# A change to a kernel

A Trainium2 kernel in Tile. Each change is traced through the code before it is run; then its result is given, and at the end why.

## The inputs

From the reference program:

~~~python
D_MODEL = 1024
BATCH = 1
SEQ = 1024
DEPTH = 2
CTX_LEN = 256
GRID_W = 64
N_MIXERS = 3
MIXER_POOL = 0
MIXER_ATTN = 1
MIXER_RET = 2
POOL_WINDOWS = (2, 4, 8, 16)
POOL_GROUP = D_MODEL // 4
ATTN_HEADS = 8
ATTN_KV_HEADS = 2
ATTN_HEAD_DIM = D_MODEL // ATTN_HEADS
ATTN_GROUP = ATTN_HEADS // ATTN_KV_HEADS
Q_BLOCK = 128
ROPE_THETA = 10000.0
RET_HEADS = 4
RET_DK = D_MODEL // RET_HEADS
RET_DV = 2 * D_MODEL // RET_HEADS
RET_CHUNK = 128
D_FF = 2816
CONV_WIDTH = 3
EPS = 1e-6
kernel_name = 'hybrid_pool_gqa_retention_convffn_dit'
_drawn_inputs = setup_inputs
def setup_inputs(seed: int = 0) -> dict:
    key = jax.random.key(seed)
    ks = jax.random.split(key, 22)
    n_pool, n_attn, n_ret = _layer_counts()
    d = D_MODEL
    def nrm(k, shape):
        return jax.random.normal(k, shape, jnp.float32)
    def w(k, shape, fan_in, gain=1.0):
        return nrm(k, shape) * (gain * fan_in ** -0.5)
    def ones_noise(k, shape):
        return 1.0 + 0.05 * nrm(k, shape)
    decay_base = jnp.asarray(np.log(2.0 ** (5 + np.arange(RET_HEADS)) - 1.0).astype(np.float32))
    return {
        'x': nrm(ks[0], (BATCH, SEQ, d)),
        'c': nrm(ks[1], (BATCH, d)),
        'ctx': nrm(ks[2], (BATCH, CTX_LEN, d)),
        'c_ctx': nrm(ks[3], (d,)),
        'ada_w': w(ks[4], (DEPTH, d, 6 * d), d, 0.5),
        'ada_b': 0.01 * nrm(ks[5], (DEPTH, 6 * d)),
        'norm_w': ones_noise(ks[6], (DEPTH, 2, d)),
        'pool_w': w(ks[7], (n_pool, 4, POOL_GROUP, POOL_GROUP), POOL_GROUP),
        'pool_b': 0.01 * nrm(ks[8], (n_pool, d)),
        'pool_scale': ones_noise(ks[9], (n_pool, d)),
        'attn_w_qkv': w(ks[10], (n_attn, d, (ATTN_HEADS + 2 * ATTN_KV_HEADS) * ATTN_HEAD_DIM), d),
        'attn_q_gain': ones_noise(ks[11], (n_attn, ATTN_HEAD_DIM)),
        'attn_k_gain': ones_noise(ks[12], (n_attn, ATTN_HEAD_DIM)),
        'attn_w_o': w(ks[13], (n_attn, ATTN_HEADS * ATTN_HEAD_DIM, d), ATTN_HEADS * ATTN_HEAD_DIM),
        'ret_w_in': w(ks[14], (n_ret, d, 2 * RET_HEADS * RET_DK + 2 * RET_HEADS * RET_DV), d),
        'ret_decay_logit': decay_base[None, None, :] + 0.1 * nrm(ks[15], (n_ret, 2, RET_HEADS)),
        'ret_gn_w': ones_noise(ks[16], (n_ret, RET_HEADS * RET_DV)),
        'ret_w_out': w(ks[17], (n_ret, RET_HEADS * RET_DV, d), RET_HEADS * RET_DV),
        'ffn_w_up': w(ks[18], (DEPTH, d, 2 * D_FF), d),
        'ffn_conv_w': w(ks[19], (DEPTH, CONV_WIDTH, 2 * D_FF), CONV_WIDTH),
        'ffn_conv_b': 0.01 * nrm(ks[20], (DEPTH, 2 * D_FF)),
        'ffn_w_down': w(ks[21], (DEPTH, D_FF, d), D_FF),
    }
def setup_inputs(seed=0):
    import zlib
    import numpy as np
    out = dict(_drawn_inputs(seed))
    spreads = {}
    factors = {'ctx': 8.0,
     'c_ctx': 3.441,
     'ada_b': 3.839,
     'pool_b': 8.0,
     'pool_scale': 3.914,
     'attn_q_gain': 8.0,
     'attn_k_gain': 8.0,
     'ffn_conv_b': 8.0}
    for name, (base, spread) in spreads.items():
        noise = np.random.default_rng([zlib.crc32(name.encode()), seed]).standard_normal(out[name].shape)
        drawn = base * np.exp(spread * noise) if base else spread * noise
        out[name] = __import__('jax').numpy.asarray(drawn.astype(out[name].dtype))
    for name, factor in factors.items():
        out[name] = (out[name] * factor).astype(out[name].dtype)
    return out
~~~

## The kernel

This version passes the check below. Parts that the changes do not touch are left out, as marked.

~~~python
from contextlib import ExitStack
import numpy as np
import concourse.bass as bass
import concourse.tile as tile
from concourse import mybir
from concourse.masks import make_identity
from concourse._compat import with_exitstack
F32 = mybir.dt.float32
F32R = mybir.dt.float32r
AF = mybir.ActivationFunctionType
ALU = mybir.AluOpType
AX = mybir.AxisListType
PSUM = bass.MemoryType.PSUM
DRAM = bass.MemoryType.DRAM
P = 128
D = 1024
KT = D // P
LAT = 1024
CTX = 256
TOK = LAT + CTX
NT = TOK // P
NLT = LAT // P
# ... lines 23 to 28 left out
GRID_W = 64
ROPE_THETA = 10000.0
WINDOWS = (2, 4, 8, 16)
SEGS = ((0, LAT), (LAT, CTX))
HEAP = 216
TM = 176
CH0 = ((0, 512), (512, 512), (1024, 256))
BAND = sum(P + w - 1 for w in WINDOWS)
# ... lines 37 to 41 left out
def _rope_table():
    pos = np.arange(LAT)
    axis = HD // 2
    inv = np.float32(ROPE_THETA) ** (-np.arange(0, axis, 2, dtype=np.float32) / np.float32(axis))
    row = (pos // GRID_W).astype(np.float32)[:, None] * inv
    col = (pos % GRID_W).astype(np.float32)[:, None] * inv
    t = np.concatenate([np.cos(row), np.cos(col), np.sin(row), np.sin(col)], axis=1)
    return np.ascontiguousarray(t.astype(np.float32))
def _band_table():
    t = np.zeros((P, BAND + EDGE), np.float32)
    p = np.arange(P)[:, None]
    o = BAND
    for g, w in enumerate(WINDOWS):
# ... lines 55 to 66 left out
def backbone(ctx: ExitStack, tc: tile.TileContext, io, out: bass.AP, dbg=None):
    nc = tc.nc
    x_in = io["x"].rearrange("b s d -> (b s) d")
    ctx_in = io["ctx"].rearrange("b s d -> (b s) d")
    ada_w = io["ada_w"]
    dram = ctx.enter_context(tc.tile_pool(name="dram", bufs=1, space=DRAM))
    x2_d = dram.tile([LAT, D], F32, name="x2_d")
    row_d = dram.tile([4, D], F32, name="row_d")
    nc.alloc_sbuf_tensor("arena", [P, HEAP * 256], F32)
    arena0 = nc.sbuf_base - HEAP * 1024
    cp = ctx.enter_context(tc.tile_pool(name="const", bufs=1))
    pp = ctx.enter_context(tc.tile_pool(name="psum", bufs=1, space=PSUM))
    ident = cp.tile([P, P], F32, name="ident")
    ones = cp.tile([P, 2, 32], F32, name="ones")
    c_t = cp.tile([P, KT, 32], F32, name="c_t")
    cols = cp.tile([P, 160], F32, name="cols")
# ... lines 83 to 89 stand in the diff
    hs = cp.tile([P, 4, 4, 8], F32, name="hs")
    stt = cp.tile([P, 8, 4], F32, name="stt")
    placed = {}
    psum = pp.tile([P, 8 * 512], F32, name="psum")
    def at(kb, *shape, r=False):
        n, o = int(np.prod(shape)), int(round(kb * 1024))
        key = o, n, r
        if key not in placed:
            placed[key] = nc.alloc_sbuf_tensor_at(
                f"a{o}_{n}{'r' if r else ''}", [P, n], F32R if r else F32, offset=arena0 + o).ap()
        v = placed[key]
        if len(shape) == 2:
            v = v.rearrange("p (a b) -> p a b", b=shape[1])
        elif len(shape) == 3:
            v = v.rearrange("p (a b c) -> p a b c", b=shape[1], c=shape[2])
        return v
    class Ring:
        def __init__(self, items):
            self.items, self.n = list(items), 0
        def __call__(self):
            self.n += 1
            return self.items[(self.n - 1) % len(self.items)]
    def bank(b):
        return psum[:, b * 512 : (b + 1) * 512]
    tm_lat, tm_ctx = at(TM, NLT, D), at(TM + 4 * NLT, NT - NLT, D)
# ... lines 115 to 119 left out
    make_identity(nc, ident)
# ... lines 121 to 124 left out
    def split(hi, lo, src, lo_eng=None):
        nc.scalar.copy(hi, src)
        (lo_eng or nc.gpsimd).tensor_tensor(out=lo, in0=src, in1=hi.bitcast(F32), op=ALU.subtract)
    def mm3(ps, lh, ll, rh, rl, first, last):
        nc.tensor.matmul(ps, lh, rh, start=first, stop=False)
        nc.tensor.matmul(ps, lh, rl, start=False, stop=False)
        nc.tensor.matmul(ps, ll, rh, start=False, stop=last)
    def rstd_a(ss, n_mean, m, r):
        nc.vector.tensor_scalar(out=m, in0=ss, scalar1=1.0 / n_mean, scalar2=EPS, op0=ALU.mult, op1=ALU.add)
        nc.scalar.activation(r, m, AF.Sqrt)
    def rstd_b(m, r, t):
        nc.vector.reciprocal(r, r)
        nc.vector.scalar_tensor_tensor(out=t, in0=m, scalar=-0.5, in1=r, op0=ALU.mult, op1=ALU.mult)
        nc.vector.tensor_tensor(out=t, in0=t, in1=r, op=ALU.mult)
        nc.vector.scalar_tensor_tensor(out=r, in0=t, scalar=1.5, in1=r, op0=ALU.add, op1=ALU.mult)
# ... lines 140 to 170 stand in the diff
        nc.sync.dma_start(tm(i), src)
        if i == 2:
            nc.sync.dma_start(bands[0], io["band"][:, 0:BAND])
            nc.sync.dma_start(edges, io["band"][:, BAND : BAND + EDGE])
        if i == 4:
            nc.sync.dma_start(rcc[0:8], io["c"].rearrange("b (k p) -> (b k) p", p=P))
            nc.sync.dma_start(rcc[8:16], io["c_ctx"].rearrange("(k p) -> k p", p=P))
    def rows_load():
        nc.sync.dma_start(r0[0:48], ada_b_rows(io, 0))
        nc.sync.dma_start(r0[48:80], io["norm_w"].rearrange("l s (k p) -> (l s k) p", p=P))
        nc.sync.dma_start(r0[80:88], io["pool_b"].rearrange("l (k p) -> (l k) p", p=P))
        nc.sync.dma_start(r0[88:96], io["pool_scale"].rearrange("l (k p) -> (l k) p", p=P))
    def rows_load2():
        nc.sync.dma_start(r1[0:48], ada_b_rows(io, 1))
        for l in range(2):
            nc.sync.dma_start(rc[2 * l][0:88], io["ffn_conv_w"][l, 0:2].rearrange("t (k p) -> (t k) p", p=P))
            nc.sync.dma_start(rc[2 * l + 1][0:44], io["ffn_conv_w"][l, 2].rearrange("(k p) -> k p", p=P))
            nc.sync.dma_start(rc[2 * l + 1][44:88], io["ffn_conv_b"][l].rearrange("(k p) -> k p", p=P))
        nc.sync.dma_start(gain[:, 0], io["attn_q_gain"].partition_broadcast(P).rearrange("p a b -> p (a b)"))
        nc.sync.dma_start(gain[:, 1], io["attn_k_gain"].partition_broadcast(P).rearrange("p a b -> p (a b)"))
    loads, loaded, used = [], {}, set()
    units0 = (1, 2, 0, 4, 3, 5)
    tenant = {}
    def queue(key, kb, fn):
        loads.append((tenant.get(kb), fn))
        tenant[kb] = key
    def pump(key=None):
        used.add(key)
        while loads and loads[0][0] in used:
            loads.pop(0)[1]()
    def queue_ada(n, kb):
        def fn():
# ... lines 203 to 212 stand in the diff
            nc.sync.dma_start(pwr[:, g], io["pool_w"][0, g].rearrange("(k p) c -> p k c", p=P))
    adab = [cols[:, 16:64], cols[:, 112:160]]
    normw = cols[:, 64:96].rearrange("p (l s k) -> p l s k", l=2, s=2)
    poolb = cols[:, 96:104]
    poolscale = cols[:, 104:112]
    def rows_in(src, a, b):
        pt, n = one(), b - a
        nc.tensor.transpose(pt[:, 0:n], src[0:n], ident[0:n, 0:n])
        nc.vector.tensor_copy(cols[:, a:b], pt[:, 0:n])
    def silu_c():
        nc.scalar.activation(c_t[:, :, 0], cols[:, 0:8], AF.Silu)
        nc.scalar.activation(c_t[:, :, 1], cols[:, 8:16], AF.Silu)
    def rows_in2():
        pt = bank(6)
        nc.tensor.transpose(pt[:, 0:48], r1[0:48], ident[0:48, 0:48])
        nc.vector.tensor_copy(cols[:, 112:160], pt[:, 0:48])
        for l in range(2):
            pt = bank(6)
            nc.tensor.transpose(pt[:, 0:88], rc[2 * l][0:88], ident[0:88, 0:88])
            nc.tensor.transpose(pt[:, 88:176], rc[2 * l + 1][0:88], ident[0:88, 0:88])
            nc.vector.tensor_copy(conv[l], pt[:, 0:176].rearrange("p (t k) -> p t k", t=4))
    def to_row(src, n, r, ps, stg):
        nc.tensor.transpose(ps[0 : n * KT, 0:P], src, ident)
        nc.vector.tensor_copy(stg[0 : n * KT], ps[0 : n * KT, 0:P])
        nc.sync.dma_start(row_d[r : r + n].rearrange("s (k p) -> (s k) p", p=P), stg[0 : n * KT])
    def row_in(dst, r):
        nc.sync.dma_start(dst, row_d[r : r + 1].partition_broadcast(P).rearrange("p a b -> p (a b)"))
    def ada_mm(n):
        wt, k, ps = loaded.pop(n), n % KT, bank(7)[:, 0:256]
        for j in range(4):
            nc.tensor.matmul(
# ... lines 244 to 255 stand in the diff
                out=mod[:, 0, u, s].rearrange("p (j b) -> p b j", b=2), in0=ptv[:, :, :, s], in1=bias, op=ALU.add)
    def scale_cols(l, sub, streams):
        for s in range(streams):
            m = mod[:, l, 3 * sub + 1, s]
            nc.vector.scalar_tensor_tensor(
                out=m, in0=m, scalar=1.0, in1=normw[:, l, sub], op0=ALU.add, op1=ALU.mult)
    ss, mm_, rs, tt_ = (st[:, q, 0:NT] for q in range(4))
    def square(i, out_, on_act):
        if on_act:
            nc.scalar.activation(out_, tm(i), AF.Square, accum_out=ss[:, i : i + 1])
        else:
            nc.vector.scalar_tensor_tensor(
                out=out_, in0=tm(i), scalar=1.0, in1=tm(i), op0=ALU.mult, op1=ALU.mult, accum_out=ss[:, i : i + 1])
# ... lines 269 to 274 stand in the diff
            for g, w in enumerate(WINDOWS):
                n = w // 2 if v == 1 else w // 2 - 1
                q = BOFF[g] + (w // 2 - 1 if v == 1 else P)
                if n:
                    nc.gpsimd.tensor_copy(bands[v][:, q : q + n], edges[:, o : o + n])
                o += n
    def scale_band(i):
        v = 1 if i in (0, NLT) else 2 if i in (NLT - 1, NT - 1) else 0
        nc.vector.tensor_scalar(out=scaled[i], in0=bands[v], scalar1=rs[:, i : i + 1], scalar2=1.0,
                                op0=ALU.mult, op1=ALU.mult)
    def window(kt, o, n):
        g = kt // 2
        w = WINDOWS[g]
        so, sn = next((a, m) for a, m in SEGS if a <= o < a + m)
        tiles = list(range(o // P, (o + n) // P))
        tiles += [i for i in (tiles[0] - 1, tiles[-1] + 1) if so <= i * P < so + sn]
        parts = []
        for i in tiles:
            first = i * P - w // 2 + 1
            a, b = max(first, o), min(i * P + P + w // 2, o + n)
            if a < b:
                parts.append((i, a, b, BOFF[g] - first))
        ps = one()
        nc.tensor.matmul(ps[:, 0:n], zero[:, 0:P], zero[:, 0:n], start=True, stop=False)
        for q, (i, a, b, sh) in enumerate(parts):
            nc.tensor.matmul(ps[:, a - o : b - o], tm(i, kt * P, (kt + 1) * P), scaled[i][:, a + sh : b + sh],
                             start=False, stop=q == len(parts) - 1)
        hi, lo = (d[:, o : o + n] for d in dts[kt])
        split(hi, lo, ps[:, 0:n], nc.vector)
    def fold_scale(s, kt):
        g, b = divmod(kt, 2)
        hi, lo, a = pwl[s][0][:, g, b], pwl[s][1][:, g, b], mod[:, 0, 1, s, kt : kt + 1]
# ... lines 307 to 324 stand in the diff
        for g in range(4):
            for b in range(2):
                hi, lo = (d[:, i * P : (i + 1) * P] for d in dts[2 * g + b])
                mm3(ps[:, g * 256 : (g + 1) * 256], hi, lo, pwl[s][0][:, g, b], pwl[s][1][:, g, b], b == 0, b == 1)
        mixps[i] = ps
    mixps = {}
    def mix_out(i, eng):
# ... lines 332 to 338 stand in the diff
                k2 = slice(2 * g, 2 * g + 2)
# ... lines 340 to 356 stand in the diff
        square(i, xh2[i], True)
# ... lines 358 to 411 stand in the diff
    hfr = Ring(at(152 + 2 * q, 512) for q in range(4))
    last = NJ - 1
    T3 = 0.648
    def ps_up(half, o, n):
        a = half * LAT + o if o < LAT else 2 * LAT + half * CTX + o - LAT
        return psum[:, a : a + n]
    class Ffn:
        def __init__(self, l, h, chunks, segs, raws, wups, wdns, ctx_fold, g_slots, cs, smalls):
            self.l, self.h, self.chunks, self.segs = l, h, chunks, segs
            self.T = sum(n for _, n in chunks)
            self.raws, self.wups, self.wdns, self.ctx_fold = raws, wups, wdns, ctx_fold
            self.g_slots, self.cs, self.small = g_slots, cs, smalls
            self.w_up = io["ffn_w_up"][l].rearrange("(k p) f -> p k f", p=P)
            self.raw, self.wd, self.g, self.c = {}, {}, {}, {}
            self.all_steps = [(half, o, n, k) for half in range(2) for o, n in chunks for k in range(KT)]
        def load(self, j, part, slot=None):
            wt = self.raws() if slot is None else slot
            if part < 2:
                c = part * DFF + j * P
# ... lines 431 to 433 left out
            self.raw[j, part] = wt
        def split_up(self, j, half):
            split(*self.wups[half], self.raw.pop((j, half)).rearrange("p (k f) -> p k f", k=KT))
        def fold(self, j):
            wt = self.raw[j, 2]
            if self.ctx_fold is not None:
                nc.gpsimd.tensor_tensor(out=self.ctx_fold, in0=wt, in1=self.g2[1], op=ALU.mult)
            nc.gpsimd.tensor_tensor(out=wt, in0=wt, in1=self.g2[0], op=ALU.mult)
        def split_down(self, j, slot=None):
            sl = slot or self.wdns()
            split(*sl[0], self.raw.pop((j, 2)))
# ... lines 445 to 451 left out
        def unit(self, j, i, half):
            gh, gl = self.g[j]
            wh, wl = self.wd[j][int(i >= NLT)]
            ps = self.small()
            c = half * 512
            mm3(ps, gh[:, i * P : (i + 1) * P], gl[:, i * P : (i + 1) * P], wh[:, c : c + 512], wl[:, c : c + 512],
                True, True)
            y = tm(i, c, c + 512)
            nc.vector.tensor_tensor(out=y, in0=y, in1=ps, op=ALU.add)
        def ident(self, j, half, a, b):
# ... lines 462 to 464 left out
        def taps(self, j, half, a, b):
# ... lines 466 to 468 left out
            def tap(t, lo, hi, d):
                nc.vector.scalar_tensor_tensor(
                    out=c[:, lo:hi], in0=ps_up(half, lo + d, hi - lo), scalar=cv[:, t, f : f + 1],
                    in1=c[:, lo:hi], op0=ALU.mult, op1=ALU.add)
# ... lines 473 to 475 left out
        def gate(self, j, a, b):
            c0, c1 = (c[:, a:b] for c in self.cs)
            nc.vector.tensor_tensor(out=c0, in0=c0, in1=c1, op=ALU.mult)
            gh, gl = self.g[j]
            split(gh[:, a:b], gl[:, a:b], c0, nc.vector)
        def conv_all(self, j, half):
            for so, sn in self.segs:
                self.ident(j, half, so, so + sn)
# ... lines 484 to 495 left out
        def block(self, j, steps, acts, units, lag):
            done = 0
            for si, s in enumerate(steps):
# ... lines 499 to 505 left out
        def steady(self, j, steps, units, lag, pops, side, single):
# ... lines 507 to 509 left out
            def add(si, fn):
                acts.setdefault(si, []).append(fn)
            add(0, lambda: self.load(j + 1, 0))
            if j:
                add(6, lambda: self.split_up(j, 1))
            add(mid, lambda: [self.load(j + 1, p) for p in (1, 2)])
            add(mid + 2, lambda: self.fold(j))
            if not single:
                add(mid + 5, lambda: self.split_down(j))
            used = 1 + max(si for si, st_ in enumerate(steps) if st_[0] == 0)
            add(max(mid + 8, used), lambda: self.split_up(j + 1, 0))
            def conv_a():
                ops = self.conv_all(j, 0)
                gap = max(1, (n - mid - 4) // (len(ops) + 1))
                for q, op in enumerate(ops):
                    add(mid + 1 + gap * (q + 1), op)
                add(mid + 2 + gap * len(ops), lambda: self.silu(0, self.T))
            if j:
                add(mid - 1, conv_a)
            for p in pops:
                add(p, lambda: side and side.pop(0)())
# ... lines 531 to 536 left out
    def hl(kb, *shape):
        n = int(np.prod(shape)) / 256
        return at(kb, *shape, r=True), at(kb + n, *shape, r=True)
    f0 = Ffn(0, h2, CH0, SEGS, raw, (hl(80, KT, P), hl(88, KT, P)), Ring([(hl(96, D), hl(104, D))]), at(156, D),
             Ring([hl(112, TOK)]), (at(122, TOK), at(127, TOK)), Ring(bank(b) for b in (5, 6, 7)))
    def play(pe, acts):
        acts = sorted(acts, key=lambda a: a[0])
# ... lines 544 to 561 left out
    def conv_acts(f, j, half, a, b, t):
        tp_ = f.taps(j, half, a, b)
        r = [(t, lambda: f.ident(j, half, a, b)), (t + 0.7, tp_[0]), (t + 1.3, tp_[1])]
        if half == 0:
            r.append((t + 2.0, lambda: f.silu(a, b)))
        return r
    co, ce = LAT, 511
    f0.g[0] = f0.g_slots()
    def queue_ffn(j, part, kb):
        queue((j, part, 0), kb, lambda: f0.load(j, part, at(kb, D)))
    for p in range(2):
        queue_ffn(0, p, raw_kb[p])
    for n in range(5 * KT, 6 * KT):
# ... lines 575 to 583 stand in the diff
        for i in range(NT):
            nc.sync.dma_start(dbg[0, i * P : (i + 1) * P], tm(i))
    turn_no = [0]
    def turn_h2(o, n, kt, banks):
        pt = banks()
        a = o // P
        for q in range(n // P):
            nc.tensor.transpose(pt[:, q * P : (q + 1) * P], xh2[a + q][:, kt * P : (kt + 1) * P], ident)
        s = 0 if o < LAT else 1
        sc, sh = mod[:, 0, 4, s, kt : kt + 1], mod[:, 0, 3, s, kt : kt + 1]
        hi, lo = (h[:, kt] for h in h2[o])
        f = hfr()[:, 0:n]
        nc.vector.tensor_scalar(out=f, in0=pt[:, 0:n], scalar1=sc, scalar2=sh, op0=ALU.mult, op1=ALU.add)
        nc.scalar.activation(hi, pt[:, 0:n], AF.Identity, scale=sc, bias=sh)
# ... lines 598 to 616 stand in the diff
    ada5 = [(0.5, lambda k=k: ada_last(k)) for k in range(KT)]
    order = ups(f0, 0, 0) + ups(f0, 1, 0) + ups(f0, 0, 512) + ups(f0, 0, co) + ups(f0, 1, 512) + ups(f0, 1, co)
    pe = turns[:3]
    for n, item in enumerate(order):
# ... lines 621 to 627 stand in the diff
    acts += [(33, lambda: f0.split_up(1, 0)), (35, lambda: f0.fold(0)), (37, lambda: f0.split_down(0))]
    acts += conv_acts(f0, 0, 1, ce, LAT, 38) + conv_acts(f0, 0, 1, co, TOK, 41)
    acts += [(41.5, lambda: f0.gate(0, 0, LAT)), (43.5, lambda: f0.gate(0, LAT, TOK))]
    play(pe, acts)
    rows = {2: 2, 5: 3}
    accs = [at(132 + 4 * s, D) for s in range(2)]
    arow = [at(140 + 4 * q, D) for q in range(2)]
    ada_list = [(u, k) for u in range(6) for k in range(KT)]
    side = []
    def ada_load(n):
        if n < len(ada_list):
            u, k = ada_list[n]
            nc.sync.dma_start(arow[n % 2], ada_w[1, k * P : (k + 1) * P, u * D : (u + 1) * D])
    def ada_op(n):
# ... lines 642 to 644 left out
        for s in range(streams):
            acc = accs[s if streams == 2 else u % 2]
            def op(s=s, acc=acc):
                cc, wt = c_t[:, k, s : s + 1], arow[n % 2]
                if k == 0:
                    nc.vector.tensor_scalar(out=acc, in0=wt, scalar1=cc, scalar2=None, op0=ALU.mult)
                else:
                    nc.vector.scalar_tensor_tensor(out=acc, in0=wt, scalar=cc, in1=acc, op0=ALU.mult, op1=ALU.add)
                if s == streams - 1:
                    ada_load(n + 2)
            ops.append(op)
# ... lines 656 to 658 left out
    def ada_reduce(u, streams):
        av = [accs[s if streams == 2 else u % 2] for s in range(streams)]
        row = av[0][:, 0:256]
        bias = adab[1][:, u * 8 : u * 8 + 8].rearrange("p (j b) -> p b j", b=2)
        def add_up():
            ps = f0.small()[:, 0:256]
            for s, acc in enumerate(av):
                for j in range(4):
                    nc.tensor.matmul(
                        ps[32 * j : 32 * j + 32], ones[:, s], acc[:, j * 256 : (j + 1) * 256],
                        start=s == 0, stop=s == streams - 1, tile_position=(0, 32 * j))
            nc.vector.tensor_copy(row, ps)
        def turn():
            pt = f0.small()
            for b in range(2):
                nc.tensor.transpose(pt[:, b * P : (b + 1) * P], row[:, b * P : (b + 1) * P], ident)
            ptv = pt[:, 0:256].rearrange("p (b j r) -> p b j r", b=2, j=4)
            for s in range(streams):
                nc.vector.tensor_tensor(out=mod[:, 1, u, s].rearrange("p (j b) -> p b j", b=2), in0=ptv[:, :, :, s],
                                        in1=bias, op=ALU.add)
            if u in (1, 4):
                scale_cols(1, u // 3, streams)
        ops = [add_up, turn]
        if u in rows:
            ops.append(lambda: to_row(mod[:, 1, u, 0], 1, rows[u], f0.small(), av[0][:, 256 : 256 + P]))
# ... lines 684 to 688 left out
    for j in range(1, last):
        f0.steady(j, f0.all_steps, f0.units_of(j - 1), 15, (10, 13, 17, 20, 23, 46), side, True)
# ... lines 691 to 695 left out
    xh_, xf_ = at(104, D), at(108, D)
# ... lines 697 to 700 left out
    vlat, vc = at(TM + 32, NLT, KVH * HD), at(156, NT - NLT, KVH * HD)
    css = [at(158 + 0.5 * q, 2, 64) for q in range(2)]
    wraws = {}
    def wq_load(cg, q):
        wt = raw().rearrange("p (k f) -> p k f", k=2)
        nc.sync.dma_start(wt, w_qkv[:, 2 * q : 2 * q + 2, cg * 512 : (cg + 1) * 512])
        wraws[cg, q] = wt
    def wq_split(cg, q, eng=None):
        hi, lo = (w[:, 2 * q : 2 * q + 2] for w in wq[cg])
        split(hi, lo, wraws.pop((cg, q)), eng)
    def stream(i):
        return int(i >= NLT)
    def norm_a(i, xh):
        nc.scalar.activation(xh, tm(i), AF.Square, accum_out=st[:, 0, i : i + 1])
        rstd_a(st[:, 0, i : i + 1], D, st[:, 1, i : i + 1], st[:, 2, i : i + 1])
# ... lines 716 to 718 left out
    def turn_tile(i, l, sub, xh, f, hi, lo, banks, on_act=False):
        s = stream(i)
        for hf in range(2):
            pt = banks()
            for q in range(4):
                nc.tensor.transpose(pt[:, q * P : (q + 1) * P], xh[:, (4 * hf + q) * P : (4 * hf + q + 1) * P], ident)
            for q in range(4):
                kt = 4 * hf + q
                o, sc, sh = (f[:, kt * P : (kt + 1) * P], mod[:, l, 3 * sub + 1, s, kt : kt + 1],
                             mod[:, l, 3 * sub, s, kt : kt + 1])
                if on_act:
                    nc.scalar.activation(o, pt[:, q * P : (q + 1) * P], AF.Identity, scale=sc, bias=sh)
                else:
                    nc.vector.tensor_scalar(out=o, in0=pt[:, q * P : (q + 1) * P], scalar1=sc, scalar2=sh,
                                            op0=ALU.mult, op1=ALU.add)
# ... lines 734 to 746 left out
    mmb = Ring(bank(b) for b in (4, 0, 1, 2, 3))
    def project(i, cg, bank_=None):
# ... lines 749 to 751 left out
        ps = []
        def mm(k):
            if not k:
                ps.append(mmb() if bank_ is None else bank_)
            mm3(ps[0], hh[:, k], hlo[:, k], wh[:, k], wl[:, k], k == 0, k == KT - 1)
        def evac():
            if cg < 2:
                nc.scalar.copy(qk[:, 4 * cg : 4 * cg + 4].rearrange("p h d -> p (h d)"), ps[0])
            else:
                nc.scalar.copy(qk[:, HEADS:NH].rearrange("p h d -> p (h d)"), ps[0][:, 0:256])
                nc.scalar.copy(vlat[:, i] if i < NLT else vc[:, i - NLT], ps[0][:, 256:512])
        return [(T3, lambda k=k: mm(k)) for k in range(KT)] + [(0, evac)]
    def shape_qk(i, which, part):
# ... lines 765 to 770 left out
        if part == 0:
            nc.scalar.activation(tmp, qv, AF.Square)
            nc.vector.tensor_reduce(out=h_[:, 0], in_=tmp, axis=AX.X, op=ALU.add)
            rstd_a(h_[:, 0], HD, h_[:, 1], h_[:, 2])
            return
        if part == 1:
            rstd_b(h_[:, 1], h_[:, 2], h_[:, 3])
            nc.vector.tensor_tensor(out=qv, in0=qv, in1=h_[:, 2, :, None].broadcast_to([P, nh, HD]), op=ALU.mult)
        eng = nc.gpsimd if which == "q" else nc.vector
        if part == 1:
            eng.tensor_tensor(out=qv, in0=qv, in1=gain[:, int(which == "k"), None].broadcast_to([P, nh, HD]),
                              op=ALU.mult)
# ... lines 783 to 787 left out
        cosv, sinv = (css[i % 2][:, e, None].broadcast_to([P, nh, 64]).rearrange("p h (a d) -> p h a d", a=2)
                      for e in range(2))
        tv = tmp.rearrange("p h d -> p (h d)").rearrange("p (e h a d) -> p e h a d", e=2, a=2, d=32)
        nc.vector.tensor_tensor(out=tv[:, 1], in0=x2b, in1=sinv, op=ALU.mult)
        eng.tensor_tensor(out=tv[:, 0], in0=x1b, in1=sinv, op=ALU.mult)
        nc.vector.tensor_tensor(out=x2b, in0=x2b, in1=cosv, op=ALU.mult)
        nc.vector.tensor_tensor(out=x1b, in0=x1b, in1=cosv, op=ALU.mult)
        nc.vector.tensor_tensor(out=x1b, in0=x1b, in1=tv[:, 1], op=ALU.subtract)
        nc.vector.tensor_tensor(out=x2b, in0=x2b, in1=tv[:, 0], op=ALU.add)
    def turn_q(i, banks):
        for hf in range(2):
            pt = banks()
            for q in range(4):
                nc.tensor.transpose(pt[:, q * P : (q + 1) * P], qks[i % 2][:, 4 * hf + q], ident)
            nc.scalar.copy(tm(i, hf * 512, (hf + 1) * 512), pt)
    def turn_k(i):
        pt = tp()
        for q in range(KVH):
            nc.tensor.transpose(pt[:, q * P : (q + 1) * P], qks[i % 2][:, HEADS + q], ident)
        kv_ = pt[:, 0 : KVH * P].rearrange("p (h t) -> p h t", h=KVH)
        split(kth[:, :, i * P : (i + 1) * P], ktl[:, :, i * P : (i + 1) * P], kv_, nc.vector)
    nc.vector.tensor_scalar(out=gain[:, 0], in0=gain[:, 0], scalar1=HD ** -0.5, scalar2=None, op0=ALU.mult)
    u20 = f0.units_of(last - 1, (8, 9))
    u21 = f0.units_of(last, (8, 9))
    f0.g[last] = hl(64, TOK)
    def shape_acts(i, which, *times):
        n = 3 if i < NLT else 2
        return [(t, lambda p=p: shape_qk(i, which, p)) for p, t in enumerate(times[:n])]
    pe = (ups(f0, 0, co) + ups(f0, 0, 0) + ups(f0, 1, co)
          + zip_items(ups(f0, 1, 0), unit_items(f0, u20[0:4] + u21[0:4]))
          + zip_items(ups(f0, 0, 512), unit_items(f0, u20[4:12]))
          + zip_items(ups(f0, 1, 512), unit_items(f0, u20[12:20])))
    acts = (conv_acts(f0, last, 0, co, co + CTX, 3.5) + conv_acts(f0, last, 0, 0, ce, 8.2)
            + conv_acts(f0, last, 1, co, co + CTX, 10.4) + [(12.2, lambda: f0.gate(last, co, co + CTX))]
            + conv_acts(f0, last, 1, 0, ce, 20.9) + [(23.5, lambda: f0.gate(last, 0, ce))]
            + conv_acts(f0, last, 0, ce, LAT, 31.2))
    acts += [(0, lambda: f0.split_up(last, 1)), (0.5, lambda: f0.split_down(last - 1)),
             (1, lambda: f0.fold(last)), (8, lambda: f0.split_down(last, (hl(132, D), hl(140, D))))]
    acts += [(t, lambda q=q: wq_load(2, q)) for q, t in enumerate((0.6, 1.1, 3, 9))]
    acts += [(t, lambda q=q: wq_split(2, q)) for q, t in enumerate((20.9, 22, 24.5, 26.5))]
    acts += [(t, lambda q=q: wq_load(0, q)) for q, t in enumerate((27, 29, 31, 33))]
    acts += [(19.5, lambda: prep_a(8)), (22.6, lambda: prep_s(8)), (25, lambda: prep_b(8, True))]
    play(pe, acts)
    pe = (unit_items(f0, u21[4:10]) + [(0.9, lambda: prep_b(9, True))] + project(8, 2) + unit_items(f0, u21[10:16])
          + [(0.9, lambda: prep_b(0))] + unit_items(f0, u21[16:20]) + project(9, 2) + [(0.2, lambda: turn_k(8))])
    acts = conv_acts(f0, last, 1, ce, LAT, 0) + [(2.2, lambda: f0.gate(last, ce, LAT))]
# ... lines 834 to 841 left out
    for i in range(NLT):
        more = i + 1 < NLT
# ... lines 844 to 906 left out
    def turn_p(n):
        u, k = divmod(n, NT)
        pt = ptb()
# ... lines 910 to 932 left out
    acts = []
# ... lines 934 to 992 left out
    def out_half(i, half):
        oh, ol = osp[i % 2]
        ps = mmb()
# ... lines 996 to 1028 left out
    f1.raws = Ring(at(o, D) for o in (96, 100, 140, 144))
# ... lines 1030 to 1042 left out
    acts = (conv_acts(f1, last, 0, 0, ce, 5.3) + conv_acts(f1, last, 1, 0, ce, 13) + [(15.4, lambda: f1.gate(last, 0, ce))]
            + conv_acts(f1, last, 0, ce, LAT, 22.1))
    play(pe, acts)
    acts = conv_acts(f1, last, 1, ce, LAT, 0) + [(2.2, lambda: f1.gate(last, ce, LAT))]
# ... lines 1047 to 1074 left out
~~~

## The check

Each version is built for the chip and then run in the instruction-level simulator with its race detector on. The run must end, and the outputs must be finite and agree with the reference within bounds. A version can fail by a data race, a semaphore race, a deadlock, NaN or inf, wrong values, a read of memory that it has not written, or a refusal by the build. The simulator fills memory that was never written with NaN and refuses most reads of bytes that still belong to an earlier tile. Tile gives a tile its slot at its first write; tiles of one tag take their slots in the order in which the code first writes them, while other ready work may be reordered; a deadlock over slots is found when the kernel is built.

## Change 1, to the kernel above

~~~diff
--- before.py
+++ after.py
@@ -83,7 +83,6 @@
     conv = [cp.tile([P, 4, 2 * NJ], F32, name=f"conv{l}") for l in range(2)]
     gain = cp.tile([P, 2, HD], F32, name="gain")
     mod = cp.tile([P, 2, 6, 2, KT], F32, name="mod")
-    zs = cp.tile([P, KT, 2], F32, name="zs")
     mixa = cp.tile([P, 2, KT], F32, name="mixa")
     mixb = cp.tile([P, 2, KT], F32, name="mixb")
     st = cp.tile([P, 4, 16], F32, name="st")
@@ -140,31 +139,26 @@
     def rstd_from(ss, n_mean, m, r, t):
         rstd_a(ss, n_mean, m, r)
         rstd_b(m, r, t)
-    ctx.enter_context(tc.manual_schedule())
     todo = []
     def on(t, *fns):
         for fn in fns:
             todo.append((t, len(todo), fn))
     raw = Ring(at(160 + 4 * q, D) for q in range(4))
     dts = [(at(10 * k, TOK, r=True), at(10 * k + 5, TOK, r=True)) for k in range(KT)]
-    pwl = [(at(80 + 16 * s, 4, 2, 256, r=True), at(88 + 16 * s, 4, 2, 256, r=True)) for s in range(2)]
+    pwl = [(at(o, 4, 2, 256, r=True), at(o + 8, 4, 2, 256, r=True)) for o in (88, 120)]
     pwr = at(144, 4, 2, 256)
-    bw = 2.125
-    bands = [at(112 + bw * v, BAND) for v in range(3)]
-    scaled = [at(112 + bw * (3 + i), BAND) for i in range(NT)]
+    bands = [at(112 + 2.125 * v, BAND) for v in range(3)]
+    scaled = [at(112 + 2.125 * (3 + i), BAND) for i in range(NT)]
     edges = at(139.75, EDGE)
-    arow0 = Ring(at(140 + q, 256) for q in range(2))
-    stage, ones_t = at(142, P), at(142.5, P)
-    mixrow = [at(112 + 4 * s, D) for s in range(2)]
-    xh2 = [at(o, D) for o in (120, 124, 128, 132, 96, 100, 104, 108, 136, 116)]
-    ys = Ring(at(152 + 4 * q, D) for q in range(2))
-    r0, r1 = at(152, P), at(152.5, P)
-    rcc = at(155, P)
-    rc = [at(153 + 0.5 * q, P) for q in range(4)]
+    zero = at(152, 512, r=True)[0:1]
+    ones_t, stage, rcc, r0 = (at(156 + 0.5 * q, P) for q in range(4))
+    r1, rc = at(152, P), [at(152.5 + 0.5 * q, P) for q in range(4)]
+    arow0, shrow = Ring(at(158 + q, 256) for q in range(2)), at(154.5, 256)
+    mixrow = [at(80 + 4 * s, D) for s in range(2)]
+    brow = [at(144 + 4 * s, D) for s in range(2)]
+    xh2 = [at(o, D) for o in (104, 108, 112, 116, 96, 100, 136, 140, 148, 132)]
+    ys = Ring(at(o, D) for o in (140, 136))
     one = Ring(bank(b) for b in range(7))
-    zero = at(156, 512, r=True)[0:1]
-    nc.gpsimd.memset(at(158, 512)[0:1], 0.0)
-    nc.scalar.copy(zero, at(158, 512)[0:1])
     nc.gpsimd.memset(ones_t, 1.0)
     for i in range(NT):
         src = x_in[i * P : (i + 1) * P] if i < NLT else ctx_in[(i - NLT) * P : (i - NLT + 1) * P]
@@ -203,10 +197,6 @@
             u, k = units0[n // KT], n % KT
             loaded[n] = at(kb, D)
             nc.sync.dma_start(loaded[n], ada_w[0, k * P : (k + 1) * P, u * D : (u + 1) * D])
-            if n == KT - 1:
-                pw_in()
-            if n == KT + 1:
-                rows_load2()
         queue(n, kb, fn)
     def pw_in():
         for g in range(4):
@@ -244,12 +234,17 @@
                 ps[32 * j : 32 * j + 32], c_t[:, k, :], wt[:, j * 256 : (j + 1) * 256],
                 start=k == 0, stop=k == KT - 1, tile_position=(0, 32 * j))
         pump(n)
-    def ada_out(u, pt):
+    def turned_rows(row, pt):
+        for b in range(2):
+            nc.tensor.transpose(pt[:, b * P : (b + 1) * P], row[:, b * P : (b + 1) * P], ident)
+        return pt[:, 0:256].rearrange("p (b j r) -> p b j r", b=2, j=4)
+    def ada_row():
         row = arow0()
         nc.vector.tensor_copy(row, bank(7)[:, 0:256])
-        for b in range(2):
-            nc.tensor.transpose(pt[:, b * P : (b + 1) * P], row[:, b * P : (b + 1) * P], ident)
-        ptv = pt[:, 0:256].rearrange("p (b j r) -> p b j r", b=2, j=4)
+        arows.append(row)
+    arows = []
+    def ada_turn(u, pt):
+        ptv = turned_rows(arows.pop(), pt)
         bias = adab[0][:, u * 8 : u * 8 + 8].rearrange("p (j b) -> p b j", b=2)
         for s in range(2):
             nc.vector.tensor_tensor(
@@ -269,6 +264,8 @@
     def rstd_of(a, b):
         rstd_from(ss[:, a:b], D, mm_[:, a:b], rs[:, a:b], tt_[:, a:b])
     def make_bands():
+        nc.gpsimd.memset(ys.items[0][0:1], 0.0)
+        nc.scalar.copy(zero, ys.items[0][0:1, 0:512])
         o = 0
         for v in (1, 2):
             nc.gpsimd.tensor_copy(bands[v], bands[0])
@@ -307,18 +304,10 @@
         nc.scalar.activation(hi, pwr[:, g, b], AF.Copy, scale=a)
         nc.vector.scalar_tensor_tensor(out=lo, in0=pwr[:, g, b], scalar=a, in1=hi.bitcast(F32),
                                        op0=ALU.mult, op1=ALU.subtract)
-    pairs = Ring(psum[:, q * D : (q + 1) * D] for q in range(3))
+    pairs = Ring(psum[:, q * D : (q + 1) * D] for q in range(2))
     def mix_cols():
         for s in range(2):
             nc.vector.tensor_tensor(out=mixa[:, s], in0=mod[:, 0, 2, s], in1=poolscale, op=ALU.mult)
-    def mix_row(s):
-        y = ys()
-        nc.vector.tensor_tensor(
-            out=y.rearrange("p (k c) -> p k c", k=KT), in0=ident[:, None].broadcast_to([P, KT, P]),
-            in1=mixa[:, s, :, None].broadcast_to([P, KT, P]), op=ALU.mult)
-        for c in (0, 512):
-            nc.tensor.matmul(bank(6), ones_t, y[:, c : c + 512], start=True, stop=True)
-            nc.scalar.copy(mixrow[s][:, c : c + 512], bank(6))
     def mix(i):
         s = int(i >= NLT)
         ps = pairs()
@@ -332,7 +321,9 @@
         y = ys()
         nc.vector.tensor_tensor(out=y, in0=mixps.pop(i), in1=mixrow[int(i >= NLT)], op=ALU.mult)
         eng.tensor_tensor(out=tm(i), in0=tm(i), in1=y, op=ALU.add)
-    def shift_cols(ps):
+    zs = at(152, KT, 32)
+    def shift_a():
+        nc.gpsimd.memset(zs, 0.0)
         for s in range(2):
             sh = mod[:, 0, 0, s]
             for g, w in enumerate(WINDOWS):
@@ -340,17 +331,18 @@
                 nc.vector.tensor_scalar(out=zs[:, k2, s], in0=sh[:, k2], scalar1=float(w), scalar2=1.0 / w,
                                         op0=ALU.mult, op1=ALU.mult)
             nc.vector.tensor_tensor(out=zs[:, :, s], in0=zs[:, :, s], in1=sh, op=ALU.subtract)
-        for g in range(4):
-            for oc in range(2):
-                k = 2 * g + oc
-                for b in range(2):
-                    nc.tensor.matmul(ps[:, 2 * k : 2 * k + 2], pwr[:, g, b, oc * P : (oc + 1) * P], zs[:, 2 * g + b],
-                                     start=b == 0, stop=b == 1)
-        psv = ps[:, 0 : 2 * KT].rearrange("p (k s) -> p k s", s=2)
+    def shift_b(ps):
+        for b in range(2):
+            for g in range(4):
+                nc.tensor.matmul(ps[32 * g : 32 * g + 32, 0:256], zs[:, 2 * g + b], pwr[:, g, b],
+                                 start=b == 0, stop=b == 1, tile_position=(0, 32 * g))
+        nc.vector.tensor_copy(shrow, ps[:, 0:256])
+    def shift_c(ps):
+        ptv = turned_rows(shrow, ps)
         for s in range(2):
-            nc.vector.tensor_tensor(out=mixb[:, s], in0=psv[:, :, s], in1=poolb, op=ALU.add)
+            m = mixb[:, s].rearrange("p (g b) -> p b g", b=2)
+            nc.vector.tensor_tensor(out=m, in0=ptv[:, :, :, s], in1=poolb.rearrange("p (g b) -> p b g", b=2), op=ALU.add)
             nc.vector.tensor_tensor(out=mixb[:, s], in0=mixb[:, s], in1=mixa[:, s], op=ALU.mult)
-    brow = [at(144 + 4 * s, D) for s in range(2)]
     def add_bias(i, eng):
         eng.tensor_tensor(out=tm(i), in0=tm(i), in1=brow[int(i >= NLT)], op=ALU.add)
     def square2(i):
@@ -358,54 +350,61 @@
     def norm2(i):
         nc.vector.tensor_scalar(out=xh2[i], in0=tm(i), scalar1=rs[:, i : i + 1], scalar2=None, op0=ALU.mult)
     def arrive(n):
-        return 20.9 + 1.46 * n + 3 * (n >= KT)
-    raw_kb, early, late = (160, 164, 168, 172), (96, 100, 104, 108), (120, 124, 128, 132)
-    tenant.update({kb: "windows" for kb in late})
+        return 20.9 + 1.46 * n + 3 * (n > KT)
+    raw_kb = (160, 164, 168, 172)
+    tenant.update({kb: "windows" for kb in (112, 116)})
+    slots = 2 * (raw_kb + (80, 84, 104, 108)) + 2 * (raw_kb + (104, 108, 112, 116)) + 2 * raw_kb
     for n in range(5 * KT):
-        more = early if n < 2 * KT else late if n < 4 * KT else raw_kb
-        queue_ada(n, (raw_kb + more)[n % 8])
+        queue_ada(n, slots[n])
+        if n == 7:
+            queue("pw", None, pw_in)
     rows_load()
-    on(7, lambda: rows_in(rcc, 0, 16), silu_c)
-    on(26, lambda: rows_in(r0, 16, 112))
-    on(42, rows_in2)
-    on(8, make_bands)
+    on(8, lambda: rows_in(rcc, 0, 16), silu_c)
+    on(9, make_bands)
+    on(25, lambda: rows_in(r0, 16, 112))
     junk = Ring(at(64 + 4 * q, D) for q in range(4))
     for i in range(NT):
-        on(5 + 1.46 * i, lambda i=i: square(i, junk(), i % 3 < 2))
+        on(5 + 1.46 * i, lambda i=i: square(i, junk(), i % 2 == 0))
     on(12.8, lambda: rstd_of(0, 5))
     on(20.5, lambda: rstd_of(5, NT))
     for i in range(NT):
         on(15 if i < 5 else 22.5, lambda i=i: scale_band(i))
-    for c, (o, n) in enumerate(CH0):
-        for kt in range(KT):
-            on((15.8, 25, 38)[c] + kt * (1.15, 1.6, 0.7)[c], lambda kt=kt, o=o, n=n: window(kt, o, n))
-    on(44, lambda: pump("windows"))
+    for kt in range(KT):
+        on(15.8 + 1.4 * kt, lambda kt=kt: window(kt, 0, 512))
+        on(28 + 1.8 * kt, lambda kt=kt: window(kt, 512, 512))
+        on(42 + 0.8 * kt, lambda kt=kt: window(kt, LAT, CTX))
+    on(49, lambda: pump("windows"))
     for n in range(5 * KT):
         on(arrive(n), lambda n=n: ada_mm(n))
     for q, u in enumerate(units0[:5]):
-        on(arrive(KT * q + 7) + 0.1, lambda u=u, q=q: ada_out(u, bank(6) if q else one()))
-    on(arrive(7) + 0.2, lambda: scale_cols(0, 0, 2))
+        t = arrive(KT * q + 7) + 0.1
+        on(t, ada_row)
+        on(t + 1.3, lambda u=u, q=q: ada_turn(u, bank(6)))
+    on(arrive(7) + 1.5, lambda: scale_cols(0, 0, 2))
     for s in range(2):
         for kt in range(KT):
-            on((33.5, 48)[s] + 0.4 * kt, lambda s=s, kt=kt: fold_scale(s, kt))
-    t = arrive(15) + 0.2
-    on(t, mix_cols, lambda: mix_row(0))
-    on(54, lambda: mix_row(1))
-    t = arrive(23) + 0.2
-    on(t, lambda: shift_cols(bank(6)), lambda: to_row(mixb, 2, 0, bank(6), stage))
-    on(t + 0.1, lambda: [row_in(brow[s], s) for s in range(2)])
-    on(arrive(31) + 0.2, lambda: scale_cols(0, 1, 2))
+            on((33.5, 50)[s] + 0.4 * kt, lambda s=s, kt=kt: fold_scale(s, kt))
+    t = arrive(15) + 1.5
+    on(t, mix_cols, lambda: to_row(mixa, 2, 2, bank(6), stage), lambda: [row_in(mixrow[s], 2 + s) for s in range(2)])
+    t = arrive(23) + 1.5
+    on(t, shift_a)
+    on(t + 2, lambda: shift_b(bank(6)))
+    on(t + 4, lambda: shift_c(bank(6)))
+    on(t + 6, lambda: to_row(mixb, 2, 0, bank(6), stage), lambda: [row_in(brow[s], s) for s in range(2)])
+    on(t + 8, rows_load2)
+    on(86, rows_in2)
+    on(arrive(31) + 1.5, lambda: scale_cols(0, 1, 2))
     for n, i in enumerate((0, 1, 2, 3, 8, 9, 4, 5, 6, 7)):
-        t = 44 + 3.3 * n
+        t = 48 + 3.5 * n
         on(t, lambda i=i: mix(i))
-        t = max(t + 3, 50 + 2.4 * n)
+        t = max(t + 3, 53 + 2.4 * n)
         on(t, lambda i=i: mix_out(i, nc.gpsimd))
-        t = max(t + 3.5, 68 + 1.2 * n)
+        t = max(t + 3.5, 70 + 1.2 * n)
         on(t, lambda i=i: add_bias(i, nc.vector))
-        on(t + 2, lambda i=i: square2(i))
+        on(t + 2 if i < 4 else 87, lambda i=i: square2(i))
         if i < 4:
             on(77, lambda i=i: norm2(i))
-    on(75, lambda: rstd_of(0, 4))
+    on(76.5, lambda: rstd_of(0, 4))
     h2 = {0: (at(0, KT, 512, r=True), at(16, KT, 512, r=True)),
           512: (at(32, KT, 512, r=True), at(48, KT, 512, r=True)),
           LAT: (at(64, KT, CTX, r=True), at(72, KT, CTX, r=True))}
@@ -575,9 +574,13 @@
         queue_ada(n, raw_kb[(n + 2) % 4])
     for n, (j, p) in enumerate(((0, 2), (1, 0), (1, 1), (1, 2))):
         queue_ffn(j, p, raw_kb[(n + 2) % 4])
-    raw = Ring(at(kb, D) for kb in (168, 172, 160, 164))
-    f0.raws = raw
+    raw.n += 2
     pump()
+    def split_first(part):
+        f0.split_up(0, part)
+        pump((0, part, 0))
+    on(83, lambda: split_first(0))
+    on(84, lambda: split_first(1))
     for _, _, fn in sorted(todo, key=lambda e: e[:2]):
         fn()
     if dbg is not None:
@@ -598,19 +601,18 @@
         eng = nc.gpsimd if turn_no[0] % 2 else nc.vector
         eng.tensor_tensor(out=lo, in0=f, in1=hi.bitcast(F32), op=ALU.subtract)
         turn_no[0] += 1
-    def split_first(part):
-        f0.split_up(0, part)
-        pump((0, part, 0))
     def ada_last(k):
         ada_mm(5 * KT + k)
         if k == KT - 1:
-            ada_out(5, bank(7)[:, 256:512])
+            ada_row()
+            ada_turn(5, bank(7)[:, 256:512])
             to_row(mod[:, 0, 5], 2, 0, bank(7), stage)
             for s in range(2):
                 row_in(g2rows[s], s)
     tp = Ring(bank(b) for b in (5, 6, 7))
     g2rows = [at(148 + 4 * s, D) for s in range(2)]
     f0.g2 = g2rows
+    ctx.enter_context(tc.manual_schedule())
     t3, t2 = Ring(bank(b) for b in (5, 6, 3)), Ring(bank(b) for b in (5, 6))
     turns = [(0.44, lambda kt=kt, o=o: turn_h2(o, 512, kt, t3)) for o in (0, 512) for kt in range(KT)]
     turns += [(0.22, lambda kt=kt: turn_h2(co, CTX, kt, t2)) for kt in range(KT)]
@@ -621,7 +623,7 @@
         pe += [item] + turns[n + 3 : n + 4]
         if n % 2 and n >= 11:
             pe += ada5[(n - 11) // 2 : (n - 9) // 2]
-    acts = [(0, lambda: split_first(0)), (0, lambda: split_first(1))]
+    acts = []
     acts += [(0.1, lambda: rstd_of(4, NT))] + [(i - 2, lambda i=i: norm2(i)) for i in range(4, NT)]
     acts += conv_acts(f0, 0, 0, 0, ce, 12) + conv_acts(f0, 0, 1, 0, ce, 21)
     acts += conv_acts(f0, 0, 0, ce, LAT, 29) + conv_acts(f0, 0, 0, co, TOK, 33)
~~~

### Trace

1. The diff in order.
 - `zs` leaves the const pool.
 - `manual_schedule` moves from before the mixer phase to after it.
 - `pwl` moves to 88-104 and 120-136 KiB. `zero`, `ones_t`, `stage`, `rcc`, `r0`, `r1`, `rc`, `arow0`, `shrow`, `mixrow`, `xh2` and `ys` get new arena places.
 - `pw_in` becomes a queue entry, and `rows_load2` a timed step.
 - `ada_out` is split into `ada_row` and `ada_turn`.
 - `make_bands` fills `zero` through `ys.items[0]`.
 - `pairs` shrinks to 2 (banks 0-3).
 - `mix_row` gives way to a DRAM round trip through `row_d[2:4]`.
 - `shift_cols` becomes `shift_a/b/c`, with column tiles in bank 6.
 - `slots` and the times change.
 - `raw.n += 2` replaces a new Ring, and `split_first` moves to times 83 and 84.

2. Queue slots. `slots` has 16+16+8 = 40 entries, which equals 5*KT. Loads 0..7 go to 160,164,168,172,80,84,104,108 with tenant None. Then "pw" has `tenant.get(None)` = None, and `pump()` puts None in `used`. Load 8 waits for key 0, which `ada_mm(0)` pumps at 20.9, before `ada_mm(8)` at 32.58. Can a `loaded.pop(n)` come too early? Load 22 (112 KiB) has tenant "windows", pumped at 49. The head before it, 21, needs key 15, used at 45.8. `ada_mm(22)` is at 56.02. Loads 32..35 need 24..27, and 36..39 need 32..35. No pop precedes its load.

3. The FFN loads: (0,0) at 160 has tenant 36 (used at 76.46), and (0,1) at 164 has tenant 37 (77.92). `split_first(0)` at 83 finds `raw[0,0]`. Loads 40 and 41 have tenants 38 and 39, used by 80.84. Load 42 has (0,0,0), pumped at 83, and 43 has (0,1,0), at 84. The last queued FFN load sits at 164, so the ring must continue at 168; `raw.n` = 2 selects item 2 = 168. `Ffn` already holds the same Ring object.

4. Is 80-96 free when `split_first` writes 80-88 and then 88-96? `mixrow` (80-88) is last read by `mix_out` n=9 at max(79.5+3, 74.6) = 82.5. `pwl[0]` hi (88-96) is last read by `mix` at 79.5. Both reads are written earlier, so they become WAR edges. `mixrow` is filled at arrive(15)+1.5 = 47.3, after ada load 13 in 84 KiB was consumed at 42.88.

5. Bands and scaled. 112+2.125*3 = 118.375, and ten scaled end at 139.625; edges start at 139.75. Windows run at 15.8..25.6, 28..40.6 and 42..47.6. `fold_scale(1,·)` into 120-136 starts at 50. Ada loads in 112-120 start at 49. First `mix(8)`, which reads `pwl[1]`, is at 62. Every overwrite follows the last window.

6. Small buffers. `zero` covers 152-154 and is read until 47.6; `make_bands` at 9 writes it by `nc.scalar.copy` from a memset row, ahead of the first window at 15.8. `zs` (8*32*4 = 1 KiB, 152-153) is memset whole at 58.98, then columns s are filled. `shift_b` reads it at 60.98. `rows_load2` writes r1/rc (152-154.5) at 66.98, and `rows_in2` reads them at 86. `shrow` is 154.5-155.5. `ones_t`, `stage`, `rcc`, `r0` fill 156-158, and `arow0` 158-160. No pair collides while live.

7. `brow` (144-152) lies on `pwr`. The last reads of `pwr` are fold_scale at 52.8 and `shift_b` at 60.98; `row_in(brow)` is at 64.98. First `add_bias` is at 70. The DRAM rows go through `row_d`, a Tile tile: rows 2,3 for mixa, 0,1 for mixb. `stage` is rewritten only after its earlier DMA in program order, a tracked WAR.

8. Shift mathematics. `zs[:, 2g+b]` is [128,32] and `pwr[:, g, b]` [128,256], giving 32 partitions by 256 columns at partition 32g. The tile position (0,32g) matches the output start. The start flag at b=0 clears only quadrant g, as the Trainium skill's PSUM page gives the zero region per bank and quadrant, so the other g groups keep their bits. All 128 partitions are written before `tensor_copy(shrow)`. After `turned_rows`, column (b, g, s) holds output column 128b+p of group g; `mixb` viewed as `p b g` has k = 2g+b. This equals the old layout.

9. `ada_row` is at arrive(8q+7)+0.1, before the next `ada_mm` restarts bank 7 (1.46 later). `ada_turn` is 1.3 later, and `arows` holds one item. `scale_cols(0,0)` is at 32.62 after the turn at 32.52, and folds start at 33.5. `poolscale` comes from r0 at 25.

10. Two pairs: `mix` n+2 is at 55+3.5n, and `mix_out` n at the larger of 51+3.5n and 53+2.4n. Each out precedes the reuse. `ys` alternates 140 and 136, clear of scaled after 47.6; the memset row at 140 was consumed at 9.

11. `xh2`. Tiles 0..3 (104-120) are squared at 72, 73.2, 74.4 and 75.6; the last ada reads there are n=28..31, ending at 69.16. rstd at 76.5 follows, and norm at 77. Tiles 4..9 are written at 87, after the last bias at 86, last mix at 79.5 and last ys at 82.5. xh2[8] is 148-152, overlapping `g2rows[0]`: its last turn (index 23) is at item 20, and `ada_last(7)` comes at item 25. hfr (152-160), which now shares bytes with `stage` and `arow0`, is also done by then. `ctx_fold` at 156 is written by `fold` at 35, after those rows.

12. Does losing `manual_schedule` break anything? In `mix`, g=0 and g=1 share a bank in disjoint columns, each with a start flag. If g=1's start ran between g=0's b=0 and b=1, the partial sum would be lost. Tile tracks PSUM per bank and keeps two TensorE instructions of a bank in queue order, so the groups should stay whole. In `window`, the zero matmul covers the columns that later ones overlap, a WAW on the same bytes. Semaphores are generated in either mode. A residual doubt stays on how the scheduler treats disjoint columns.

13. Legality: gpsimd touches only SBUF in the new memsets. `zs` and `pwr` are both F32. `turned_rows` uses the F32 ident. `split_first` and `f0` exist before the todo loop runs.

14. No fault found. The riskiest access is the auto-scheduled `mix` accumulation with two groups per bank, closed by bank-level order. Next is the `split_first` write over `mixrow`, closed by `mix_out` at 82.5 before 83. The forecast is a pass.

Verdict before the run: it passes the check (chance of passing: 80 in 100).

### Result

The version passed the check.

## Why change 1 passed

A near version read memory that it had not written, or went out of bounds:

~~~text
RuntimeError: Attempt to read data for sbuf tensor a138624_538_128 (id: 59) accessed memory that's potentially conflicting with
  - a139264_1024_157 (line 98, id: 88)
~~~

From that version to this one (the hunks that bear on the fault; 12 others are left out):

~~~diff
--- before.py
+++ after.py
@@ -156,9 +154,9 @@
     ones_t, stage, rcc, r0 = (at(156 + 0.5 * q, P) for q in range(4))
     r1, rc = at(152, P), [at(152.5 + 0.5 * q, P) for q in range(4)]
-    arow0 = Ring(at(158 + q, 256) for q in range(2))
+    arow0, shrow = Ring(at(158 + q, 256) for q in range(2)), at(154.5, 256)
     mixrow = [at(80 + 4 * s, D) for s in range(2)]
     brow = [at(144 + 4 * s, D) for s in range(2)]
-    xh2 = [at(o, D) for o in (104, 108, 112, 116, 120, 124, 128, 132, 96, 100)]
-    ys = Ring(at(o, D) for o in (136, 140))
+    xh2 = [at(o, D) for o in (104, 108, 112, 116, 96, 100, 136, 140, 148, 132)]
+    ys = Ring(at(o, D) for o in (140, 136))
     one = Ring(bank(b) for b in range(7))
     nc.gpsimd.memset(ones_t, 1.0)
@@ -310,16 +309,4 @@
         for s in range(2):
             nc.vector.tensor_tensor(out=mixa[:, s], in0=mod[:, 0, 2, s], in1=poolscale, op=ALU.mult)
-    def mix_diag(s):
-        y = ys()
-        nc.vector.tensor_tensor(
-            out=y.rearrange("p (k c) -> p k c", k=KT), in0=ident[:, None].broadcast_to([P, KT, P]),
-            in1=mixa[:, s, :, None].broadcast_to([P, KT, P]), op=ALU.mult)
-        diags[s] = y
-    diags = {}
-    def mix_row(s):
-        y = diags[s]
-        for c, b in ((0, 4), (512, 5)):
-            nc.tensor.matmul(bank(b), ones_t, y[:, c : c + 512], start=True, stop=True)
-            nc.scalar.copy(mixrow[s][:, c : c + 512], bank(b))
     def mix(i):
         s = int(i >= NLT)
@@ -396,13 +386,12 @@
             on((33.5, 50)[s] + 0.4 * kt, lambda s=s, kt=kt: fold_scale(s, kt))
     t = arrive(15) + 1.5
-    on(t, mix_cols, lambda: mix_diag(0), lambda: mix_diag(1))
-    on(t + 3, lambda: mix_row(0))
-    on(t + 7, lambda: mix_row(1))
+    on(t, mix_cols, lambda: to_row(mixa, 2, 2, bank(6), stage), lambda: [row_in(mixrow[s], 2 + s) for s in range(2)])
     t = arrive(23) + 1.5
     on(t, shift_a)
     on(t + 2, lambda: shift_b(bank(6)))
+    on(t + 4, lambda: shift_c(bank(6)))
     on(t + 6, lambda: to_row(mixb, 2, 0, bank(6), stage), lambda: [row_in(brow[s], s) for s in range(2)])
     on(t + 8, rows_load2)
-    on(t + 16, rows_in2)
+    on(86, rows_in2)
     on(arrive(31) + 1.5, lambda: scale_cols(0, 1, 2))
     for n, i in enumerate((0, 1, 2, 3, 8, 9, 4, 5, 6, 7)):
~~~

The place most easily broken is the reuse of 136-144 KiB by `ys`, which lies on the end of the `scaled` bands. `scaled[8]` starts at 112 + 2.125 × 11 = 135.375 KiB, byte 138624, and holds 538 floats, ending at 140776. The `ys` tile at 136 KiB starts at byte 139264, inside it.

The last window, `window(7, LAT, 256)` at 42 + 0.8 × 7 = 47.6, reads `scaled[8]`. The near version had `ys = Ring(at(o, D) for o in (136, 140))` and ran `mix_diag(0)` at `arrive(15) + 1.5` = 47.3. Its `y = ys()` took 136 KiB, 0.3 before that window. The message names exactly these tensors: a read of `a138624_538_128` against `a139264_1024_157`. The later-issued read met bytes then owned by the newer name.

The rule comes from the check: most reads of bytes that another tile has taken are refused. Ordering edges do not cure it, because the code writes the overwrite before the read.

Here step 47.3 runs `to_row(mixa, 2, 2, bank(6), stage)` and `row_in(mixrow[s], 2 + s)` instead, which touch no `ys` slot. `ys()` is first called by `mix_out` at 53, taking 140 KiB, and 136 KiB follows at 55.4. Both come after 47.6. The rows land in 80-88 KiB, whose last ada reader is at 42.88.

The trace in hindsight. The forecast was right. Step 10 decided it, with `ys` "clear of scaled after 47.6", resting on step 5's window times 42..47.6 and the band end at 139.625 KiB. Step 4 closed the new `mixrow` place: filled at 47.3, last read at 82.5, overwritten at 83.

Steps 12 and 14 rest on the bank rule. Step 12 infers from queue order that the `mix` groups "should stay whole", and step 14 calls the risk "closed by bank-level order". Between two TensorE instructions Tile gives queue order only. The steps hold.

The result settles step 12's doubt for this build in the simulator: the mixer phase without `manual_schedule` gave right values with two groups per bank. Behaviour on a chip was not run. Step 11 takes the item numbers 20 and 25 from the printed loop; for those numbers the left-out `ups` matters only in that `order` must have at least 26 items. No second fault was named.

To carry over. When hand-placed buffers share an arena and steps are sorted by time, compute for each call that takes a ring slot the time of its first write, and compare it with the last read of every overlapping tensor. A helper that borrows a slot early, as `mix_diag` did, can precede that read by one small step.
